# A change to a kernel

A Trainium2 kernel in raw Bass. Each change is traced through the code before it is run; then its result is given, and at the end why.

## The inputs

From the reference program:

~~~python
D_MODEL = 1024
BATCH = 1
SEQ = 512
DEPTH = 2
EPS = 1e-6
RWKV_HEADS = 8
RWKV_HEAD_DIM = 64
RWKV_DIM = RWKV_HEADS * RWKV_HEAD_DIM
DECAY_LORA = 64
AAA_LORA = 64
GATE_LORA = 160
RWKV_IN = 3 * RWKV_DIM + DECAY_LORA + AAA_LORA + GATE_LORA
GN_EPS = 64e-5
MLA_HEADS = 4
MLA_NOPE = 64
MLA_ROPE = 32
MLA_QK = MLA_NOPE + MLA_ROPE
MLA_V = 64
MLA_DIM = MLA_HEADS * MLA_V
Q_LORA = 192
KV_LORA = 128
MLA_IN = Q_LORA + KV_LORA + MLA_ROPE
ROPE_THETA = 10000.0
Q_BLOCK = 128
GMLP_GROUPS = 4
GMLP_GROUP_DIM = 64
GMLP_DIM = GMLP_GROUPS * GMLP_GROUP_DIM
CHUNK = 128
GMLP_IN = 2 * GMLP_DIM
N_IN = RWKV_IN + MLA_IN + GMLP_IN
D_MIX = RWKV_DIM + MLA_DIM + GMLP_DIM
MEM_TOKENS = 256
MEM_HEADS = 4
MEM_HEAD_DIM = 64
MEM_DIM = MEM_HEADS * MEM_HEAD_DIM
N_GROUPS = 4
EXPERTS_PER_GROUP = 8
N_EXPERTS = N_GROUPS * EXPERTS_PER_GROUP
TOP_K = 2
D_EXPERT = 512
MOE_BLOCK = 128
kernel_name = 'hybrid_rwkv7_mla_gmlp_memxattn_hmoe'
~~~

The reference program's inputs, by name, type and shape:

~~~text
x: float32 [1, 512, 1024]
mem: float32 [1, 256, 1024]
positions: int32 [1, 512]
norm_mix_g: float32 [2, 1024]
w_in: float32 [2, 1024, 2688]
shift_mu: float32 [2, 1824]
rwkv_w0: float32 [2, 512]
rwkv_w_up: float32 [2, 64, 512]
rwkv_a0: float32 [2, 512]
rwkv_a_up: float32 [2, 64, 512]
rwkv_g_up: float32 [2, 160, 512]
rwkv_k_k: float32 [2, 512]
rwkv_k_a: float32 [2, 512]
rwkv_r_k: float32 [2, 8, 64]
rwkv_ln_g: float32 [2, 512]
rwkv_ln_b: float32 [2, 512]
mla_q_norm_g: float32 [2, 192]
mla_w_uq: float32 [2, 192, 384]
mla_kv_norm_g: float32 [2, 128]
mla_w_ukv: float32 [2, 128, 512]
mla_q_g: float32 [2, 96]
mla_k_g: float32 [2, 96]
gmlp_v_norm_g: float32 [2, 256]
gmlp_ws: float32 [2, 4, 128, 128]
gmlp_b: float32 [2, 4, 128]
w_out: float32 [2, 1024, 1024]
mem_norm_g: float32 [1024]
mem_w_kv: float32 [1024, 512]
mem_k_g: float32 [64]
norm_mem_g: float32 [2, 1024]
mem_w_q: float32 [2, 1024, 256]
mem_q_g: float32 [2, 64]
mem_w_o: float32 [2, 256, 1024]
norm_ffn_g: float32 [2, 1024]
moe_w_group: float32 [2, 1024, 4]
moe_b_group: float32 [2, 4]
moe_w_expert: float32 [2, 1024, 32]
moe_b_expert: float32 [2, 32]
moe_w1: float32 [2, 32, 1024, 512]
moe_w3: float32 [2, 32, 1024, 512]
moe_w2: float32 [2, 32, 512, 1024]
~~~

## The kernel

This version passes the check below. Parts that the changes do not touch are left out, as marked.

~~~python
import numpy as np
import concourse.bass as bass
from concourse import mybir
from contextlib import ExitStack
F32 = mybir.dt.float32
I32 = mybir.dt.int32
ALU = mybir.AluOpType
ACT = mybir.ActivationFunctionType
AX = mybir.AxisListType.X
P = 128
DEPTH, SEQ, D = 2, 512, 1024
NT = SEQ // P
KD = D // P
MEM = 256
RC = 4
RH, RN = 8, 64
# ... lines 17 to 21 left out
CAP = 64
# ... lines 23 to 31 left out
TILE = [(P * (j % 4), P, j // 4, True) for j in range(15)] + [(384, 96, 3, False), (0, P, 4, False),
# ... lines 33 to 42 left out
class Chain:
    def __init__(self, sem):
        self.sem, self.n = sem, 0
    def on(self, eng):
        def step(ins):
            self.n += 1
            ins.then_inc(self.sem, 1)
            eng.wait_ge(self.sem, self.n)
        return step
def build(nc, xT_d, memT_d, pos_d, inv_d, colp_d, memcol_d, w_in_d, lora_d, gup_d, gup2_d, wuq_d, wukv_d, wsT_d,
          gb_d, w_out_d, wkv_d, wm_d, wr_d, br_d, we_d, out_d):
# ... lines 54 to 59 stand in the diff
        held = [ExitStack()]
        def sem(name):
            stage.append(held[0].enter_context(nc.semaphore(name)))
            return stage[-1]
# ... lines 64 to 76 left out
        s_yg1 = [ctx.enter_context(nc.semaphore(f"first_rows_gathered{i}")) for i in range(NT)]
        s_yg2 = [ctx.enter_context(nc.semaphore(f"second_rows_gathered{i}")) for i in range(NT)]
# ... lines 79 to 84 stand in the diff
            return layer_sems[-1]
        B = [ctx.enter_context(nc.psum_tensor(f"bank{i}", [P, 512], F32)) for i in range(8)]
        xT = sb("xT", [P, KD, SEQ])
# ... lines 88 to 90 left out
        ident = sb("ident", [P, P])
        ones_mean = sb("ones_mean", [P, P])
        ones = sb("ones", [P, P])
        head_sum = sb("head_sum", [P, P])
        head_mean = sb("head_mean", [P, P])
        head_centre = sb("head_centre", [P, P])
# ... lines 97 to 105 stand in the diff
        slot_iota = sb("slot_iota", [P, SEQ])
        slot0 = sb("slot0", [P, NE])
        epsc = sb("epsc", [P, 6])
# ... lines 109 to 135 left out
        def ring_view(unit, first, n):
            return ring[:, unit, first:first + n]
# ... lines 138 to 194 left out
        def root_by_tile(eng, out, src):
            for i in range(NT):
                rows = slice(32 * i, 32 * i + 32)
# ... lines 198 to 245 left out
        def combine_scale(eng, i, done):
            eng.wait_ge(s_yg1[i], 16 * done)
            eng.activation(yg[0][i], yg[0][i], ACT.Copy, scale=gate1[:, i:i + 1]).then_inc(s_cs, 1)
# ... lines 249 to 276 left out
        s_gc = sem("pool_const")
# ... lines 278 to 304 left out
        with nc.Block() as block:
            @block.sync
            def _(eng):
                eng.dma_start(memx, memT_d).then_inc(s_im, 16)
                eng.dma_start(memcol, memcol_d).then_inc(s_mc, 16)
                eng.dma_start(wkv, wkv_d).then_inc(s_ik, 16)
                eng.dma_start(smalli[:, 0:NT], pos_d).then_inc(s_in, 16)
                eng.dma_start(small[:, 0:HALF], inv_d).then_inc(s_in, 16)
                eng.dma_start(xT[:, :, :], xT_d).then_inc(s_ix, 16)
# ... lines 314 to 319 stand in the diff
                g = gch.on(eng)
                def fill(t, v):
                    g(eng.memset(t, v))
                def keep(t, pattern, base, cm, op, other):
                    g(eng.affine_select(out=t, in_=t, compare_op=op, fill=other, base=base, pattern=pattern,
                                        channel_multiplier=cm))
# ... lines 326 to 328 left out
                fill(ones_mean[:, :], 1.0 / D)
                fill(epsc[:, 0:1], EPS)
                fill(epsc[:, 1:2], GN_EPS)
# ... lines 332 to 337 stand in the diff
                    fill(t[0:64, 0:64], v)
                    fill(t[64:128, 64:128], v)
                g(eng.tensor_tensor(head_centre[:, :], ident[:, :], head_mean[:, :], ALU.subtract))
                eng.sem_inc(s_gc, 1)
# ... lines 342 to 344 left out
                keep(mask4[:, 0, :], [[-1, P]], 0, 1, ALU.is_gt, 0.0)
                keep(mask4[:, 1, :], [[1, P]], 0, -1, ALU.is_gt, 0.0)
                keep(mask4[:, 2, :], [[1, P]], 0, -1, ALU.is_ge, 0.0)
# ... lines 348 to 367 stand in the diff
                        fill(head_pick[64 * e:64 * e + 64, c, 2 * c + e:2 * c + e + 1], 1.0)
                fill(lat_pick[:, :, :], 0.0)
                fill(lat_pick[:, 0:2, 0:1], 1.0 / 192)
# ... lines 371 to 381 left out
            def _(eng):
# ... lines 383 to 410 left out
                eng.sem_inc(s_done, 1)
# ... lines 412 to 427 left out
            def _(eng):
                a = ach.on(eng)
                eng.wait_ge(s_gc, 1)
# ... lines 431 to 458 left out
            def _(eng):
# ... lines 460 to 471 left out
                eng.wait_ge(s_gc, 1)
# ... lines 473 to 484 left out
                eng.wait_ge(s_gc, 2)
# ... lines 486 to 491 left out
        for layer in range(DEPTH):
# ... lines 493 to 511 left out
            X1, X5 = [fours(ring_view(0, 2048 * z, 2048)) for z in range(2)]
            X2, X6 = [fours(ring_view(2, 2048 * z, 2048)) for z in range(2)]
            AT, bonus = [fours(ring_view(3, 2048 * z, 2048)) for z in range(2)]
            BT = fours(ring_view(5, 2048, 2048))
# ... lines 516 to 524 left out
            hf, kk_rs = ring[:, 5, 2048:2048 + P], ring[:, 5, 3072:3584]
            s_hg, s_kz = sem("head_give_ready"), sem("kk_factors_zeroed")
# ... lines 527 to 532 stand in the diff
                return ap.rearrange("p c (n t) -> p (c n) t", t=P)
# ... lines 534 to 539 stand in the diff
                    if layer:
                        load_columns(eng, lay)
                        eng.wait_ge(s_yg1[NT - 1], 16 * layer)
                        load_w_in(eng, lay, (1, 0, 2, 4, 5))
                    eng.dma_start(lora_w[:, :], lora_d[lay].rearrange("a p n -> p (a n)")).then_inc(s_par, 16)
                    eng.dma_start(gup_w[:, :], gup_d[lay].rearrange("a p n -> p (a n)")).then_inc(s_par, 16)
                    eng.dma_start(gup2_w[:, :], gup2_d[lay].rearrange("a p n -> p (a n)")).then_inc(s_par, 16)
                    eng.dma_start(wuq[:, :, :], wuq_d[lay].rearrange("a p k n -> p (a k) n")).then_inc(s_par, 16)
                    eng.dma_start(wukv[:, :], wukv_d[lay].rearrange("a p n -> p (a n)")).then_inc(s_par, 16)
# ... lines 549 to 554 stand in the diff
                    if layer:
                        combine_gather(eng, ys_d[0:NE * CAP, :])
                        scale_first(eng, layer)
                    g(eng.memset(shp[:, :, 0:1], 0.0))
                    g(eng.memset(head_give[:, :, :], 0.0))
                    for i in range(NT):
                        v = head_give[:, :, :].rearrange("p c (e n) -> p c e n", e=2)
                        g(eng.affine_select(out=v, in_=v, compare_op=ALU.not_equal, fill=1.0, base=-32 * i,
                                            pattern=[[-2, RC], [-1, 2], [0, RN]], channel_multiplier=1))
# ... lines 564 to 569 stand in the diff
                    def evict(n):
                        j = TILE_ORDER[n]
                        _, w, _, shifted = TILE[j]
                        eng.wait_ge(s_pj, n + 1)
                        if shifted:
                            m = sum(TILE[x][3] for x in TILE_ORDER[:n])
                            if m >= 2:
                                eng.wait_ge(s_sh, m - 1)
                            eng.activation(shp[:, m % 2, 1:SEQ + 1], B[n % 4][:, :], ACT.Copy).then_inc(s_pad, 1)
                        else:
                            eng.activation(dest[j][0:w, :], B[n % 4][0:w, :], ACT.Copy).then_inc(s_pad, 1)
# ... lines 581 to 602 left out
                    eng.wait_ge(s_col, 16 * layer + 16)
# ... lines 604 to 606 left out
                    eng.sem_inc(s_b5, 1)
# ... lines 608 to 621 left out
                    eng.activation(flat(kk_sq), flat(X1), ACT.Square).then_inc(s_b2, 1)
# ... lines 623 to 629 left out
                    eng.activation(flat(X6), flat(X6), ACT.Exp).then_inc(s_ex, 1)
                    eng.activation(flat(X3), flat(X5), ACT.Exp).then_inc(s_ex, 1)
                    eng.activation(fexp, fexp, ACT.Exp).then_inc(s_ex, 1)
                    evict(14)
                    eng.activation(flat(X2), flat(X5), ACT.Exp, scale=-1.0).then_inc(s_ex, 1)
                    evict(15)
                    eng.wait_ge(s_sh, 15)
# ... lines 637 to 643 stand in the diff
                        eng.activation(gv[:, i, :], B[(NTILE + i) % 4][:, 0:256], ACT.Copy)
                        eng.activation(kr[:, i, :], B[(NTILE + i) % 4][:, 256:288], ACT.Copy).then_inc(s_pad, 1)
                @block.vector
                def _(eng):
# ... lines 648 to 660 left out
                    eng.wait_ge(s_col, 16 * layer + 16)
# ... lines 662 to 684 left out
                    for c in range(RC):
                        eng.tensor_scalar(X1[:, c, :], kT[:, c, :], col("k_k", c), None, ALU.mult).then_inc(s_b1, 1)
# ... lines 687 to 708 left out
                    eng.tensor_tensor(flat(X6), flat(X5), flat(X3), ALU.subtract).then_inc(s_cr, 1)
# ... lines 710 to 712 left out
                    eng.wait_ge(s_ex, 1)
                    eng.wait_ge(s_pj, U3_DONE)
# ... lines 715 to 720 stand in the diff
                    v(last)
                    v(eng.tensor_tensor(flat(kT), flat(kT), flat(X6), ALU.mult))
# ... lines 723 to 736 stand in the diff
                @block.tensor
                def _(eng):
                    def lora_a():
# ... lines 740 to 746 left out
                    def lora_decay():
# ... lines 748 to 752 left out
                    def kk_sums():
# ... lines 754 to 756 left out
                    def kk_spread():
                        eng.wait_ge(s_hg, 1)
# ... lines 759 to 768 stand in the diff
                        keep_busy(B[7], 10, 4 * P)
                        for i in range(NT - 1):
# ... lines 771 to 780 left out
                    eng.wait_ge(s_w1, layer + 1)
# ... lines 782 to 785 left out
                    if layer:
                        token_means(eng, NT - 1, B[2 * NT - 2], s_xsq, s_xms)
# ... lines 788 to 794 stand in the diff
                        if n >= 4:
                            eng.wait_ge(s_pad, n - 3)
# ... lines 797 to 804 left out
                    eng.wait_ge(s_win[5], 16 * layer + 16)
                    for i in range(NT):
# ... lines 807 to 812 left out
                        if n in between:
                            between[n]()
# ... lines 815 to 821 stand in the diff
            T1j = ring_view(4, 1792, 1024).rearrange("p (h t) -> p h t", h=2 * RH)
            Wm = [ap.rearrange("p (h t) -> p h t", h=RH) for ap in (ring_view(4, 0, 512), h_flat[:, 3584:4096])]
# ... lines 824 to 836 left out
            s_bz, s_wb, s_kv = sem("state_blocks_zeroed"), sem("tril_ak_v"), sem("state_kv")
            s_wbc = sem("tril_ak_v_copied")
# ... lines 839 to 851 stand in the diff
                return ap.rearrange("p (a two j) -> p a two j", two=2, j=2 << L)[:, :, 1, :]
            def packed(ap, L):
                return ap.rearrange("p (h a j) -> p h a j", h=4, j=2 << L)
            def packed1(ap, L):
                return ap.rearrange("p (a j) -> p a j", j=2 << L)
            def four(ap):
# ... lines 858 to 874 stand in the diff
                        s, tok = n % 2, slice(n * P, (n + 1) * P)
# ... lines 876 to 878 left out
                    def out_local(n, m, Z):
                        s = n % 2
                        for c in range(RC):
                            for e in range(2):
                                rows = slice(64 * e, 64 * e + 64)
                                last = nc.tensor.matmul(B[6 + s][rows, c * P:(c + 1) * P], Z[:, c, rows],
                                                        big[s][:, 2 * c + e, m, :],
                                                        start=n == 0 and m == 3 and c == 0,
# ... lines 887 to 893 stand in the diff
                        for s in range(2):
                            n = n0 + s
                            tok = slice(n * P, (n + 1) * P)
                            for c in range(RC):
# ... lines 898 to 901 left out
                                for e in range(2):
                                    rows = slice(64 * e, 64 * e + 64)
# ... lines 904 to 909 left out
                                for m, (lt, rt) in enumerate(((kT, AT), (BT, rT), (kT, rT))):
                                    for e in range(2):
                                        rows = slice(64 * e, 64 * e + 64)
# ... lines 913 to 916 left out
                        eng.wait_ge(s_am, 2 * n0 + 4)
                        for s in range(2):
                            n = n0 + s
                            tok = slice(n * P, (n + 1) * P)
# ... lines 921 to 931 left out
                        if n0:
# ... lines 933 to 942 stand in the diff
                                    for R in HALVES:
                                        last = nc.tensor.matmul(packed1(B[q][R, i * 32:(i + 1) * 32], L),
                                                                big[q // 2][R, 4 * (q % 2) + i, 0, R],
# ... lines 946 to 956 stand in the diff
                                                                T1c[R, 4 * q + i, :], start=True, stop=True)
                                last.then_inc(s_u1, 1)
                        for s in range(2):
                            for h in range(RH):
                                last = nc.tensor.matmul(B[s][:, h * 64:(h + 1) * 64], big[s][:, h, 1, :],
# ... lines 962 to 968 stand in the diff
                                                           ident[0:64, 0:64])
                            last.then_inc(s_xt, 1)
                            for h in range(RH):
                                last = nc.tensor.matmul(B[2 + s][0:64, h * 64:(h + 1) * 64], big[s][64:128, h, 0, 0:64],
# ... lines 973 to 979 stand in the diff
                                                        T1j[0:64, RH * s + h, :], start=True, stop=True)
                            last.then_inc(s_u1, 1)
                        if n0 == 0:
                            eng.wait_ge(s_xz, 1)
# ... lines 984 to 990 stand in the diff
                                    last = nc.tensor.matmul(B[4][:, c * P:(c + 1) * P], AT[:, c, tok],
# ... lines 992 to 1002 left out
                            if n < NT - 1:
                                for h in range(RH):
                                    rows = slice(64 * (h % 2), 64 * (h % 2) + 64)
# ... lines 1006 to 1012 left out
                            if n < NT - 1:
                                for h in range(RH):
                                    rows = slice(64 * (h % 2), 64 * (h % 2) + 64)
# ... lines 1016 to 1020 left out
                            out_local(n, 2, fours(flat(Um))).then_inc(s_y, 1)
                            if n == 1:
                                eng.wait_ge(s_l1, 3)
                                eng.wait_ge(s_yc, 1)
                                for i in range(NT):
                                    t, rows = slice(i * P, (i + 1) * P), slice(32 * i, 32 * i + 32)
# ... lines 1027 to 1033 left out
                @block.gpsimd
                def _(eng):
# ... lines 1036 to 1055 stand in the diff
                        if n0:
                            eng.wait_ge(s_y, n0)
                        for s in range(2):
                            eng.wait_ge(s_a0, n0 + s + 1)
                            for e in range(2):
                                eng.activation(big[s].rearrange("p (c two) m t -> p two c m t", two=2)[:, e, :, 0, :],
                                               four(B[6 * s + e][:, :]), ACT.Copy).then_inc(s_am, 1)
                        for i in range(3 * n0, 3 * n0 + 6):
                            dst = (Vt, Bt, Kt)[i % 3][(i // 3) % 2]
                            eng.wait_ge(s_tr, i + 1)
                            eng.activation(dst, B[i % 2][:, :], ACT.Copy).then_inc(s_tc, 1)
# ... lines 1067 to 1075 left out
                        else:
                            eng.wait_ge(s_lc, 1)
                            eng.activation(lat, lat, ACT.Sqrt, bias=epsc[:, 0:1]).then_inc(s_l3, 1)
# ... lines 1079 to 1085 stand in the diff
                            last.then_inc(s_xe, 1)
                        for s in range(2):
                            eng.wait_ge(s_wb, n0 + s + 1)
                            eng.activation(flat(Wm[s]), B[s][:, :], ACT.Copy).then_inc(s_wbc, 1)
                        for s in range(2):
                            eng.wait_ge(s_xt, n0 + s + 1)
                            eng.activation(XLc[0:64, RH * s:RH * s + RH, :],
                                           B[4 + s][0:64, :].rearrange("p (h t) -> p h t", h=RH),
                                           ACT.Copy).then_inc(s_xc, 1)
                        for s in range(2):
                            n = n0 + s
                            eng.wait_ge(s_u, n + 1)
                            eng.activation(flat(Um), B[2][:, :], ACT.Copy).then_inc(s_uc, 1)
                            eng.wait_ge(s_y, n + 1)
                            eng.activation(rT[:, :, n * P:(n + 1) * P], fours(B[6 + s][:, :]), ACT.Copy).then_inc(s_yc, 1)
                @block.vector
                def _(eng):
                    v = vch.on(eng)
                    k = 0
                    for n0 in (0, 2):
# ... lines 1106 to 1110 left out
                        for s in range(2):
                            n = n0 + s
                            for h in range(RH):
                                g = RH * n + h
                                eng.wait_ge(s_g4, g // 2 + 1)
                                eng.tensor_tensor(big[s][:, h, 1:4, :],
# ... lines 1117 to 1126 stand in the diff
                            eng.transpose(quarter(XLc, q).rearrange("p h t -> p (h t)"),
                                          quarter(XUc, q).rearrange("p h t -> p (h t)")).then_inc(s_xd, 1)
                        if n0:
                            eng.wait_ge(s_lt, 1)
# ... lines 1131 to 1142 stand in the diff
                                if L < 4:
                                    x = odd(quarter(XUc, q), L)
                                    eng.tensor_tensor(x, packed(B[4 + q][:, 0:P], L), x, ALU.add).then_inc(s_xa, 1)
# ... lines 1146 to 1152 left out
                                last.then_inc(s_xa, 1)
                            if L < 4:
                                turn_blocks(3)
                        for s in range(2):
                            k += 1
                            eng.wait_ge(s_t1, k)
                            eng.tensor_copy(T1j[0:64, RH * s:RH * s + RH, :],
                                            B[2 + s][0:64, :].rearrange("p (h t) -> p h t", h=RH)).then_inc(s_tm, 1)
                        for s in range(2):
                            eng.wait_ge(s_u1, k - 1 + s)
                            eng.tensor_copy(XU[s][0:64, :, 64:128],
                                            B[6 + s][0:64, :].rearrange("p (h t) -> p h t", h=RH)).then_inc(s_xa, 1)
                        for s in range(2):
                            n = n0 + s
                            if n:
                                eng.wait_ge(s_w, n)
                                eng.wait_ge(s_wbc, n + 1)
                                eng.tensor_tensor(flat(Wm[s]), B[4][:, :], flat(Wm[s]), ALU.add).then_inc(s_wc, 1)
# ... lines 1171 to 1181 left out
                            else:
                                v(eng.tensor_copy(Stmp, kv))
                                eng.wait_ge(s_bz, 2)
# ... lines 1185 to 1195 left out
                            for e in range(2):
                                rows = slice(64 * e, 64 * e + 64)
# ... lines 1198 to 1253 left out
            def copy_probs(eng, n):
# ... lines 1255 to 1258 left out
                eng.activation(PT[h % 2][:, 0:i + 1, i * P:(i + 1) * P],
                               b_turned[n % 2][:, 0:(i + 1) * P].rearrange("p (j q) -> p j q", q=P),
                               ACT.Copy).then_inc(s_pc, 1)
            def mla_out(eng, h):
                rows = slice(64 * (h % 2), 64 * (h % 2) + 64)
                eng.wait_ge(s_pv, h + 1)
                eng.activation(hT[rows, 4 + h // 2, :], b_pv[h % 2][rows, :], ACT.Copy).then_inc(s_oc, 1)
# ... lines 1266 to 1279 left out
            def pv(eng, h):
                rows = slice(64 * (h % 2), 64 * (h % 2) + 64)
# ... lines 1282 to 1290 left out
            with nc.Block() as block:
                @block.sync
                def _(eng):
                    eng.dma_start(wsm, wsT_d[lay].rearrange("a p g n -> p (a g) n")).then_inc(s_gw, 16)
                    for half in range(2):
                        for c in range(2):
                            eng.dma_start(gbb[64 * half:64 * half + 64, c, :],
                                          gb_d[lay, 2 * c + half, :].broadcast_to([64, P])).then_inc(s_gb, 16)
                    eng.wait_ge(s_gn7, RC)
                    eng.dma_start(ring[:, 5, :], wm_d[lay].rearrange("a p n -> p (a n)")).then_inc(s_wm, 16)
                    eng.wait_ge(s_go, RC)
                    for z in range(2):
                        eng.dma_start(ring[:, 3 + z, :], w_out_d[lay, :, 4096 * z:4096 * z + 4096].rearrange("a p n -> p (a n)")
                                      ).then_inc(s_wo[z], 16)
                @block.gpsimd
                def _(eng):
                    eng.memset(gn_rs, 0.0).then_inc(s_gz, 1)
                    eng.wait_ge(s_gw, 16)
                    eng.tensor_tensor(wsm, wsm, mask4[:, 2:3, :].to_broadcast([P, 4, P]),
                                      ALU.mult).then_inc(s_ws, 1)
                    eng.wait_ge(s_gb, 64)
                    eng.wait_ge(s_ws, 1)
                    for c in range(2):
                        eng.wait_ge(s_gm2, c + 1)
                        eng.tensor_tensor(hT[:, 6 + c, :], hT[:, 6 + c, :], uT[:, c, :], ALU.mult).then_inc(s_gmo, 1)
                @block.tensor
                def _(eng):
# ... lines 1318 to 1409 left out
                def _(eng):
# ... lines 1411 to 1413 left out
                    def keep(c):
                        eng.activation(rT[:, c, :], B[c][:, :], ACT.Copy).then_inc(s_gn2, 1)
# ... lines 1416 to 1483 left out
                def _(eng):
# ... lines 1485 to 1614 left out
            def scores_x(eng, c):
# ... lines 1616 to 1618 left out
                for i in range(NT):
                    for e in range(2):
                        rows = slice(64 * e, 64 * e + 64)
# ... lines 1622 to 1709 left out
            gmax, gsum, m1, m2, ratio, _g1, _g2, idx, slot = [small[:, 4 * z:4 * z + 4] for z in range(9)]
# ... lines 1711 to 1797 left out
            with nc.Block() as block:
                @block.sync
                def _(eng):
# ... lines 1801 to 1855 left out
                def _(eng):
                    eng.wait_ge(s_wm, 16)
                    eng.tensor_tensor(wmq, wmq, colp[:, COLS["g_mem"]:COLS["g_mem"] + KD].unsqueeze(2)
                                      .to_broadcast([P, KD, 2 * P]), ALU.mult).then_inc(s_wq, 1)
                    eng.tensor_tensor(wr[:, :, :], wr[:, :, :], colp[:, COLS["g_ffn"]:COLS["g_ffn"] + KD].unsqueeze(2)
                                      .to_broadcast([P, KD, NG + NE]), ALU.mult).then_inc(s_wq, 1)
                @block.tensor
                def _(eng):
# ... lines 1864 to 2007 left out
                def _(eng):
# ... lines 2009 to 2060 left out
                def _(eng):
# ... lines 2062 to 2224 left out
            with nc.If(n_more > (1 if FINAL else 0)):
                with nc.Fori(1 if FINAL else 0, n_more) as j:
                    e = nc.values_load(smalli[0:1, bass.ds(16 + j, 1)], min_val=0, max_val=NE - 1)
                    b = nc.values_load(smalli[0:1, bass.ds(32 + j, 1)], min_val=1, max_val=SEQ // CAP - 1)
                    with nc.Block() as block:
                        @block.sync
                        def _(eng):
                            for j in range(3):
                                load_unit(eng, None, j, e, o_sem["w"])
                            eng.wait_ge(o_sem["w"], 48)
# ... lines 2235 to 2255 left out
                                                 stop=True).then_inc(o_sem["add"], 1)
                        @block.scalar
                        def _(eng):
                            eng.wait_ge(o_sem["g"], 1)
                            eng.activation(xr0, B[0][:, :], ACT.Copy).then_inc(o_sem["xr"], 1)
                            eng.wait_ge(o_sem["up"], 1)
                            eng.activation(hr[0], B[3][:, :], ACT.Copy).then_inc(o_sem["hr"], 1)
                            eng.wait_ge(o_sem["th"], 1)
                            eng.activation(sg[0], up_half(B[4], 0), ACT.Silu).then_inc(o_sem["sg"], 1)
                            eng.wait_ge(o_sem["spt"], 1)
                            eng.activation(spread, B[1][:, :], ACT.Copy).then_inc(o_sem["spc"], 1)
# ... lines 2267 to 2290 left out
                                eng.wait_ge(o_sem["add"], k + 1)
# ... lines 2292 to 2302 left out
            def _(eng):
                combine_gather(eng, ys_d)
            @block.scalar
            def _(eng):
                for i in range(NT):
                    combine_scale(eng, i, DEPTH)
            @block.vector
            def _(eng):
                combine_adds(eng, DEPTH)
            @block.tensor
            def _(eng):
                keep_busy(B[7], 10, 4 * P)
                for i in range(NT):
                    combine_flip(eng, i)
            @block.sync
            def _(eng):
                for i in range(NT):
                    eng.wait_ge(s_ca, 2 * i + 2)
                    eng.dma_start(out_d[:, :, i * P:(i + 1) * P], xT[:, :, i * P:(i + 1) * P]).then_inc(s_out, 16)
                eng.wait_ge(s_out, 16 * NT)
# ... lines 2323 to 2325 left out
    L = DEPTH
# ... lines 2327 to 2387 left out
~~~

## The check

Each version is built for the chip and then run in the instruction-level simulator with its race detector on. The run must end, and the outputs must be finite and agree with the reference within bounds. A version can fail by a data race, a semaphore race, a deadlock, NaN or inf, wrong values, a read of memory that it has not written, or a refusal by the build. The simulator fills memory that was never written with NaN and refuses most reads of bytes that still belong to an earlier tile. The race detector takes semaphore waits and drains, with what follows from them, as order. Queue order serves between TensorE's matmuls and transposes, except in the row-tile case below; on another engine it does not order a compute instruction's write after an earlier compute instruction's read, whatever the distance. It also counts as data races, when nothing orders them, two engines on one PSUM bank and 32-partition quadrant, reads included; two matmuls from different row tiles of one tiling mode into one bank and quadrant; and two Pool instructions in which different Q7 cores both read or both write the same 16 partitions, the cores being counted from each operand's start partition. A wait on an engine's compute instruction covers its earlier compute instructions. Most reads of SBUF or PSUM bytes last written under another tensor's name are refused, padding included.

## Change 1, to the kernel above

~~~diff
--- before.py
+++ after.py
@@ -54,6 +54,14 @@
     ctx = ExitStack()
     with ctx:
         ys_d = nc.dram_tensor("expert_rows", (NE * CAP + CAP, D), F32, kind="Internal").ap()
+        am_d = nc.dram_tensor("decay_products", (NT * RH, P + 1, P), F32, kind="Internal").ap()
+        li_d = nc.dram_tensor("block_inverses", (NT * RH, P + 1, P), F32, kind="Internal").ap()
+        HALVES = (slice(0, 64), slice(64, P))
+        def diagonal_blocks(mat, z):
+            step = 16 * P + 16
+            return bass.AP(mat.tensor, z * P * step, [[step, P], [P, 16], [1, 16]])
+        def diagonal_halves(mat, R, m0, m1):
+            return mat[m0:m1, R, R].rearrange("m i j -> i m j")
         def sb(name, shape, dt=F32):
             return ctx.enter_context(nc.sbuf_tensor(name, shape, dt))
         stage = []
@@ -79,6 +87,7 @@
         s_win = [ctx.enter_context(nc.semaphore(f"w_in_loaded{c}")) for c in range(6)]
         s_col = ctx.enter_context(nc.semaphore("columns_loaded"))
         s_w1 = ctx.enter_context(nc.semaphore("first_weights_scaled"))
+        s_lz = ctx.enter_context(nc.semaphore("block_inverses_blanked"))
         layer_sems = []
         def layer_sem(name):
             layer_sems.append(ctx.enter_context(nc.semaphore(name)))
@@ -97,9 +106,8 @@
         before = sb("before", [P, P])
         mask4 = sb("mask4", [P, 4, P])
         causal = sb("causal", [P, P])
-        pair = sb("pair", [P, 32])
-        eye = sb("eye", [P, 64])
-        lvl = sb("lvl", [P, 5, 32])
+        lvl = sb("lvl", [P, 2, 32])
+        zero64 = sb("zero64", [P, 64])
         scan_keep = sb("scan_keep", [P, SEQ])
         head_pick = sb("head_pick", [P, RC, 32])
         lat_pick = sb("lat_pick", [P, 3, 32])
@@ -314,6 +322,10 @@
                 load_w_in(eng, slice(0, 1), (3,))
                 load_columns(eng, slice(0, 1))
                 load_w_in(eng, slice(0, 1), (1, 0, 2, 4, 5))
+                eng.wait_ge(s_gc, 1)
+                for R in HALVES:
+                    eng.dma_start(diagonal_halves(li_d, R, 0, NT * RH),
+                                  zero64[R, :].unsqueeze(1).to_broadcast([64, NT * RH, 64])).then_inc(s_lz, 16)
                 eng.wait_ge(s_in, 16 * 2)
             @block.gpsimd
             def _(eng):
@@ -332,6 +344,7 @@
                 fill(epsc[:, 2:3], 0.0)
                 fill(epsc[:, 3:5], EPS / D)
                 fill(epsc[:, 5:6], EPS * EPS)
+                fill(zero64[:, :], 0.0)
                 eng.sem_inc(s_gc, 1)
                 for t, v in ((head_sum, 1.0), (head_mean, 1.0 / RN)):
                     fill(t[:, :], 0.0)
@@ -348,20 +361,14 @@
                 keep(mask4[:, 3, :], [[1, P]], 0, -1, ALU.is_ge, 0.0)
                 fill(causal[:, :], 0.0)
                 keep(causal[:, :], [[-1, P]], 0, 1, ALU.is_ge, -BIG)
-                wide = ring_view(5, 3584, 384).rearrange("p (l t) -> p l t", l=6)
-                fill(wide[:, 5, :], 0.0)
-                keep(wide[:, 5, :], [[-2, 64]], -1, 1, ALU.not_equal, 1.0)
-                fill(wide[:, 0:5, :], 1.0)
-                for L in range(5):
-                    b = 2 << L
-                    v = wide[:, L, :].rearrange("p (a j) -> p a j", j=b)
+                wide = ring_view(5, 3584, 128).rearrange("p (l t) -> p l t", l=2)
+                fill(wide[:, :, :], 1.0)
+                for l, b in enumerate((16, 32)):
+                    v = wide[:, l, :].rearrange("p (a j) -> p a j", j=b)
                     keep(v, [[-2 * b, 64 // b], [0, b]], 0, 1, ALU.is_ge, 0.0)
                     keep(v, [[2 * b, 64 // b], [0, b]], b, -1, ALU.is_gt, 0.0)
-                for R in (slice(0, 64), slice(64, P)):
-                    odd = slice(R.start // 2, R.stop // 2)
-                    g(eng.tensor_copy(lvl[R, :, :], wide[R, 0:5, odd]))
-                    g(eng.tensor_copy(pair[R, :], wide[R, 5, odd]))
-                    g(eng.tensor_copy(eye[R, :], ident[R, R]))
+                for R in HALVES:
+                    g(eng.tensor_copy(lvl[R, :, :], wide[R, :, R.start // 2:R.stop // 2]))
                 fill(head_pick[:, :, :], 0.0)
                 for c in range(RC):
                     for e in range(2):
@@ -527,6 +534,14 @@
             s_wp, s_ap, s_th, s_ta = sem("decay_lora"), sem("a_lora"), sem("decay_tanh"), sem("a_tanh")
             s_cr, s_ex, s_bp, s_bs, s_el = (sem("cum_ready"), sem("decay_exps"), sem("bonus_product"),
                                             sem("bonus_summed"), sem("elementwise_done"))
+            s_ab, s_ea, s_eac = sem("a_and_b_ready"), sem("a_halves_done"), sem("a_halves_copied")
+            s_ao, s_ai, s_bm = sem("a_halves_stored"), sem("a_blocks_loaded"), sem("a_blocks_masked")
+            s_lb, s_lo = sem("blocks_inverted"), sem("block_inverses_stored")
+            s_li = [sem(f"inverse_start_loaded{z}") for z in range(2)]
+            a_half = ring_view(0, 2048, 2048).rearrange("p (m j) -> p m j", j=64)
+            a_blk, l_blk = [ring_view(2, 2048 + 512 * z, 512).rearrange("p (z r c) -> p z r c", z=2, r=16)
+                            for z in range(2)]
+            blk_t = ring_view(2, 3072, 112)
             def flat(ap):
                 return ap.rearrange("p c t -> p (c t)")
             def chunks(ap):
@@ -534,6 +549,11 @@
             NTILE = len(TILE_ORDER)
             PLACE = {j: n for n, j in enumerate(TILE_ORDER)}
             R_DONE, K_DONE, V_DONE, U3_DONE = PLACE[3] + 1, PLACE[7] + 1, PLACE[11] + 1, PLACE[15] + 1
+            XLc = ring_view(2, 3072, 1024).rearrange("p (h t) -> p h t", h=2 * RH)
+            def load_starts(eng, z):
+                for R in HALVES:
+                    eng.dma_start(XLc[R, :, :], diagonal_halves(li_d, R, 2 * RH * z, 2 * RH * z + 2 * RH)
+                                  ).then_inc(s_li[z], 16)
             with nc.Block() as block:
                 @block.sync
                 def _(eng):
@@ -549,6 +569,22 @@
                     eng.dma_start(wr[:, :, :], wr_d[lay].rearrange("a p k n -> p (a k) n")).then_inc(s_par, 16)
                     eng.dma_start(brb[:, :], br_d[lay].broadcast_to([P, NG + NE])).then_inc(s_par, 16)
                     eng.wait_ge(s_par, 16 * NPAR)
+                    eng.wait_ge(s_eac, NT)
+                    for R in HALVES:
+                        eng.dma_start(diagonal_halves(am_d, R, 0, NT * RH), a_half[R, :, :]).then_inc(s_ao, 16)
+                    eng.wait_ge(s_ao, 32)
+                    eng.wait_ge(s_bp, 1)
+                    for z in range(2):
+                        eng.dma_start(a_blk[:, z, :, :].rearrange("p r c -> p (r c)"),
+                                      diagonal_blocks(am_d, z)).then_inc(s_ai, 16)
+                    if not layer:
+                        eng.wait_ge(s_lz, 32)
+                    eng.wait_ge(s_lb, 1)
+                    for z in range(2):
+                        eng.dma_start(diagonal_blocks(li_d, z),
+                                      l_blk[:, z, :, :].rearrange("p r c -> p (r c)")).then_inc(s_lo, 16)
+                    eng.wait_ge(s_lo, 32)
+                    load_starts(eng, 0)
                 @block.gpsimd
                 def _(eng):
                     g = gch.on(eng)
@@ -564,6 +600,11 @@
                     eng.sem_inc(s_hg, 1)
                     eng.wait_ge(s_bs, 1)
                     eng.memset(kk_rs, 0.0).then_inc(s_kz, 1)
+                    eng.wait_ge(s_ai, 32)
+                    g(eng.affine_select(out=l_blk, in_=a_blk, compare_op=ALU.is_gt, fill=0.0, base=0,
+                                        pattern=[[0, 2], [1, 16], [-1, 16]], channel_multiplier=0))
+                    eng.affine_select(out=l_blk, in_=l_blk, compare_op=ALU.not_equal, fill=1.0, base=0,
+                                      pattern=[[0, 2], [1, 16], [-1, 16]], channel_multiplier=0).then_inc(s_bm, 1)
                 @block.scalar
                 def _(eng):
                     a = ach.on(eng)
@@ -637,7 +678,14 @@
                     eng.activation(gd, gd, ACT.Tanh, scale=0.5)
                     a(eng.activation(sg2, t14[0:32, :], ACT.Tanh, scale=0.5))
                     eng.sem_inc(s_b8, 1)
-                    for n in range(16, NTILE):
+                    evict(16)
+                    for z in range(2):
+                        eng.wait_ge(s_ea, z + 1)
+                        for e in range(2):
+                            eng.activation(a_half.rearrange("p (z m e) j -> p z e m j", z=2, e=2)[:, z, e],
+                                           B[4 + 2 * z + e][:, :].rearrange("p (m j) -> p m j", j=64),
+                                           ACT.Copy).then_inc(s_eac, 1)
+                    for n in range(17, NTILE):
                         evict(n)
                     for i in range(NT):
                         eng.wait_ge(s_pj, NTILE + i + 1)
@@ -715,6 +763,8 @@
                     v(eng.scalar_tensor_tensor(out=flat(AT), in0=flat(X1), scalar=-1.0, in1=flat(X6),
                                                op0=ALU.mult, op1=ALU.mult))
                     v(eng.tensor_tensor(flat(X1), flat(X1), flat(X4), ALU.mult))
+                    eng.wait_ge(s_ex, 4)
+                    eng.tensor_tensor(flat(BT), flat(X1), flat(X2), ALU.mult).then_inc(s_ab, 1)
                     for c in range(RC):
                         last = eng.tensor_scalar(X6[:, c, :], X4[:, c, :], col("k_a", c), half0[:, 8 + c:9 + c],
                                                  ALU.mult, ALU.add)
@@ -723,14 +773,20 @@
                     for c in range(RC):
                         eng.scalar_tensor_tensor(out=X4[:, c, :], in0=rT[:, c, :], scalar=col("r_k", c),
                                                  in1=kT[:, c, :], op0=ALU.mult, op1=ALU.mult).then_inc(s_bp, 1)
-                    eng.wait_ge(s_ex, 4)
                     eng.wait_ge(s_bp, 4)
-                    v(eng.tensor_tensor(flat(BT), flat(X1), flat(X2), ALU.mult))
                     v(eng.tensor_tensor(flat(kT), flat(kT), flat(X2), ALU.mult))
                     v(eng.tensor_tensor(flat(rT), flat(rT), flat(X3), ALU.mult))
                     eng.wait_ge(s_b8, 1)
                     v(eng.tensor_scalar(gd, gd, 0.5, 0.5, ALU.mult, ALU.add))
                     v(eng.tensor_scalar(sg2, sg2, 0.5, 0.5, ALU.mult, ALU.add))
+                    eng.wait_ge(s_bm, 1)
+                    for j in range(1, 15):
+                        left, below = 15 - j, slice(j + 1, 16)
+                        t = blk_t[:, 0:2 * left * j].rearrange("p (z i c) -> p z i c", z=2, i=left)
+                        v(eng.tensor_tensor(t, l_blk[:, :, below, j:j + 1].to_broadcast([P, 2, left, j]),
+                                            l_blk[:, :, j:j + 1, 0:j].to_broadcast([P, 2, left, j]), ALU.mult))
+                        v(eng.tensor_tensor(l_blk[:, :, below, 0:j], l_blk[:, :, below, 0:j], t, ALU.add))
+                    eng.sem_inc(s_lb, 1)
                     for c in range(RC):
                         eng.wait_ge(s_bs, 2 + c)
                         v(eng.tensor_tensor(bonus[:, c, :], B[4 + c][:, :], vT[:, c, :], ALU.mult))
@@ -759,10 +815,24 @@
                         eng.wait_ge(s_b4, 1)
                         for c in range(RC):
                             heads_given(B[4 + c], c, kk_rs).then_inc(s_b7, 1)
+                    def early_a():
+                        eng.wait_ge(s_ab, 1)
+                        for z in range(2):
+                            for m in range(RH):
+                                n, c = 2 * z + m // RC, m % RC
+                                for e in range(2):
+                                    rows = slice(64 * e, 64 * e + 64)
+                                    for R in HALVES:
+                                        tok = slice(n * P + R.start, n * P + R.stop)
+                                        last = nc.tensor.matmul(B[4 + 2 * z + e][R, m * 64:(m + 1) * 64],
+                                                                AT[rows, c, tok], BT[rows, c, tok], start=True,
+                                                                stop=True)
+                            last.then_inc(s_ea, 1)
                     def bonus_sums():
                         eng.wait_ge(s_kn, 1)
                         for c in range(RC):
                             eng.wait_ge(s_bp, c + 1)
+                            eng.wait_ge(s_eac, c + 1)
                             nc.tensor.matmul(B[4 + c][:, :], head_sum[:, :], X4[:, c, :], start=True,
                                              stop=True).then_inc(s_bs, 1)
                     if layer:
@@ -788,7 +858,7 @@
                     else:
                         nc.tensor.matmul(B[3][:, :], ones_mean[:, :], xsum, start=True, stop=True).then_inc(s_x0, 1)
                     first_products(2, KD).then_inc(s_pj, 1)
-                    between = {5: lora_a, 6: lora_decay, 10: kk_sums, 11: kk_spread, NTILE + 1: bonus_sums}
+                    between = {5: lora_a, 6: lora_decay, 10: kk_sums, 11: kk_spread, 16: early_a, NTILE + 1: bonus_sums}
                     for n, j in list(enumerate(TILE_ORDER))[1:]:
                         u0, w, unit, _s = TILE[j]
                         eng.wait_ge(s_win[unit], 16 * layer + 16)
@@ -815,7 +885,6 @@
             big = [ring[:, n, :].rearrange("p (h m t) -> p h m t", h=RH, m=4) for n in range(2)]
             XU = [ring_view(2, 1024 * n, 1024).rearrange("p (h t) -> p h t", h=RH) for n in range(2)]
             XUc = ring_view(2, 2048, 1024).rearrange("p (h t) -> p h t", h=2 * RH)
-            XLc = ring_view(2, 3072, 1024).rearrange("p (h t) -> p h t", h=2 * RH)
             h_flat = hT[:, :, :].rearrange("p k t -> p (k t)")
             Vt, Bt, Kt = [[h_flat[:, 512 * (3 * n + q):512 * (3 * n + q) + 512] for n in range(2)] for q in range(3)]
             T1c = ring_view(4, 1280, 512).rearrange("p (h t) -> p h t", h=2 * RH)
@@ -839,13 +908,12 @@
             s_tr, s_tc = sem("chunk_transposed"), sem("chunk_copied")
             s_g4, s_gm = sem("products_done"), sem("products_masked")
             s_a0, s_am = sem("a_products_done"), sem("a_products_kept")
-            s_xi, s_xz = sem("inverse_start_by_pool"), sem("inverse_zeroed")
+            s_xz = sem("inverse_zeroed")
             s_x0, s_xt, s_xc = sem("inverse_start"), sem("inverse_flipped"), sem("inverse_flip_copied")
             s_xd, s_xe = sem("inverse_flipped_by_dve"), sem("inverse_diagonal_copied")
             s_t1, s_tm, s_u1, s_xa = sem("level_a"), sem("level_a_masked"), sem("level_b"), sem("level_added")
             s_w, s_wc, s_u, s_uc = sem("w_done"), sem("w_copied"), sem("u_done"), sem("u_copied")
             s_y, s_yc, s_st, s_stc = sem("y_done"), sem("y_copied"), sem("state_done"), sem("state_kept")
-            HALVES = (slice(0, 64), slice(64, P))
             def odd(ap, L):
                 return ap.rearrange("p h (a two j) -> p h a two j", two=2, j=2 << L)[:, :, :, 1, :]
             def odd1(ap, L):
@@ -858,17 +926,15 @@
                 return ap.rearrange("p (h t) -> p h t", h=4)
             def quarter(ap, q):
                 return ap[:, 4 * q:4 * q + 4, :]
-            def start_block(eng, step, s):
-                for R in HALVES:
-                    step(eng.tensor_tensor(even(XLc[R, RH * s:RH * s + RH, :]), even(big[s][R, :, 0, R]),
-                                           pair[R, :].unsqueeze(1).to_broadcast([64, RH, 32]), ALU.mult))
-                x = even(XLc[:, RH * s:RH * s + RH, :])
-                return eng.tensor_tensor(x, x, even1(eye[:, :]).unsqueeze(1).to_broadcast([P, RH, 32]), ALU.add)
-            def even(ap):
-                return ap.rearrange("p h (a two) -> p h a two", two=2)[:, :, :, 0]
-            def even1(ap):
-                return ap.rearrange("p (a two) -> p a two", two=2)[:, :, 0]
+            LEVELS = (3, 4)
+            NL = len(LEVELS)
+            ADDED = 4 * NL + 2
             with nc.Block() as block:
+                @block.sync
+                def _(eng):
+                    eng.wait_ge(s_u1, ADDED)
+                    load_starts(eng, 1)
+                    eng.wait_ge(s_li[1], 32)
                 @block.tensor
                 def _(eng):
                     def out_state(n):
@@ -887,7 +953,7 @@
                                                         stop=m == 2 and c == RC - 1)
                         return last
                     for n0 in (0, 2):
-                        turned, levels = 16 * (n0 // 2), 22 * (n0 // 2)
+                        turned, levels = 4 * (NL - 1) * (n0 // 2), ADDED * (n0 // 2)
                         if n0:
                             eng.wait_ge(s_wbc, 2)
                             eng.wait_ge(s_stc, 2)
@@ -933,10 +999,10 @@
                             nc.tensor.transpose(B[6][:, 0:P], lat_rows, ident[:, :]).then_inc(s_lt, 1)
                         eng.wait_ge(s_tc, 3 * n0 + 6)
                         eng.wait_ge(s_gm, RH * n0 + 2 * RH)
-                        for L in range(5):
+                        for l, L in enumerate(LEVELS):
                             for q in range(4):
-                                if L:
-                                    eng.wait_ge(s_xa, levels + 4 * (L - 1) + q + 1)
+                                if l:
+                                    eng.wait_ge(s_xa, levels + 4 * (l - 1) + q + 1)
                                 else:
                                     eng.wait_ge(s_x0, n0 + q // 2 + 1)
                                 for i in range(4):
@@ -946,11 +1012,11 @@
                                                                 odd1(XUc[R, 4 * q + i, :], L), start=True, stop=True)
                                 last.then_inc(s_t1, 1)
                             for q in range(4):
-                                eng.wait_ge(s_tm, levels + 4 * L + q + 1)
-                                if n0 and not L and q == 2:
+                                eng.wait_ge(s_tm, levels + 4 * l + q + 1)
+                                if n0 and not l and q == 2:
                                     eng.wait_ge(s_lc, 1)
-                                if L:
-                                    eng.wait_ge(s_xd, turned + 4 * (L - 1) + q + 1)
+                                if l:
+                                    eng.wait_ge(s_xd, turned + 4 * (l - 1) + q + 1)
                                 for i in range(4):
                                     for R in HALVES:
                                         last = nc.tensor.matmul(B[4 + q][R, i * 32:(i + 1) * 32], XLc[R, 4 * q + i, :],
@@ -962,7 +1028,7 @@
                                                         Vt[s][:, h * 64:(h + 1) * 64], start=True, stop=True)
                             last.then_inc(s_wb, 1)
                         for s in range(2):
-                            eng.wait_ge(s_xa, levels + 16 + 2 * (s + 1))
+                            eng.wait_ge(s_xa, levels + 4 * (NL - 1) + 2 * (s + 1))
                             eng.wait_ge(s_xe, n0 + s + 1)
                             for h in range(RH):
                                 last = nc.tensor.transpose(B[4 + s][0:64, h * 64:(h + 1) * 64], XU[s][0:64, h, 0:64],
@@ -973,7 +1039,7 @@
                                                         XU[s][64:128, h, 64:128], start=True, stop=True)
                             last.then_inc(s_t1, 1)
                         for s in range(2):
-                            eng.wait_ge(s_tm, levels + 20 + s + 1)
+                            eng.wait_ge(s_tm, levels + 4 * NL + s + 1)
                             eng.wait_ge(s_xc, n0 + s + 1)
                             for h in range(RH):
                                 last = nc.tensor.matmul(B[6 + s][0:64, h * 64:(h + 1) * 64], XLc[0:64, RH * s + h, :],
@@ -984,7 +1050,7 @@
                         for s in range(2):
                             n = n0 + s
                             tok = slice(n * P, (n + 1) * P)
-                            eng.wait_ge(s_xa, levels + 20 + (s + 1))
+                            eng.wait_ge(s_xa, levels + 4 * NL + (s + 1))
                             if n:
                                 eng.wait_ge(s_stc, n)
                                 for c in range(RC):
@@ -1036,20 +1102,10 @@
                     eng.memset(STb[0], 0.0).then_inc(s_bz, 1)
                     eng.memset(STb[1], 0.0).then_inc(s_bz, 1)
                     g = gch.on(eng)
-                    for n0 in (0, 2):
-                        if n0:
-                            eng.wait_ge(s_xa, 22)
-                        for R in HALVES:
-                            g(eng.tensor_copy(XLc[R, :, :].rearrange("p h (a two) -> p h a two", two=2)[:, :, :, 1],
-                                              eye[R, :].rearrange("p (a two) -> p a two", two=2)[:, :, 1]
-                                              .unsqueeze(1).to_broadcast([64, 2 * RH, 32])))
-                        eng.wait_ge(s_am, 2 * n0 + 2)
-                        start_block(eng, g, 0).then_inc(s_xi, 1)
-                        eng.wait_ge(s_xi, n0 // 2 + 1)
-                        if n0 == 0:
-                            g(eng.memset(XU[0][64:128, :, 0:64], 0.0))
-                            g(eng.memset(XU[1][64:128, :, 0:64], 0.0))
-                            eng.sem_inc(s_xz, 1)
+                    eng.wait_ge(s_bz, 2)
+                    g(eng.memset(XU[0][64:128, :, 0:64], 0.0))
+                    g(eng.memset(XU[1][64:128, :, 0:64], 0.0))
+                    eng.sem_inc(s_xz, 1)
                 @block.scalar
                 def _(eng):
                     for n0 in (0, 2):
@@ -1079,7 +1135,7 @@
                             eng.wait_ge(s_gs, 1)
                             eng.activation(g_rs, g_rs, ACT.Sqrt, scale=1.0 / RN, bias=epsc[:, 0:1]).then_inc(s_l3, 1)
                         for s in range(2):
-                            eng.wait_ge(s_xa, 22 * (n0 // 2) + 12 + 2 * (s + 1))
+                            eng.wait_ge(s_xa, ADDED * (n0 // 2) + 4 * (NL - 2) + 2 * (s + 1))
                             for R in HALVES:
                                 last = eng.activation(XU[s][R, :, R.start:R.start + 32],
                                                       XUc[R, RH * s:RH * s + RH, 0:32], ACT.Copy)
@@ -1117,10 +1173,8 @@
                                                   B[2 + g % 4][:, 0:3 * P].rearrange("p (m t) -> p m t", m=3),
                                                   mask4[:, 1:4, :], ALU.mult).then_inc(s_gm, 1)
                                 if s and h == 5:
-                                    eng.wait_ge(s_xi, n0 // 2 + 1)
+                                    eng.wait_ge(s_li[n0 // 2], 32)
                                     start_flip(0).then_inc(s_x0, 1)
-                        eng.wait_ge(s_am, 2 * n0 + 4)
-                        v(start_block(eng, v, 1))
                         start_flip(1).then_inc(s_x0, 1)
                         def turn_blocks(q):
                             eng.wait_ge(s_xa, k - 3 + q)
@@ -1131,12 +1185,12 @@
                             eng.tensor_copy(lat.rearrange("p (i j) -> p i j", j=2),
                                             B[6][:, 0:P].rearrange("p (i s) -> p i s", s=32)[:, :, 0:2]
                                             ).then_inc(s_lc, 1)
-                        for L in range(5):
+                        for l, L in enumerate(LEVELS):
                             for q in range(4):
                                 k += 1
                                 eng.wait_ge(s_t1, k)
                                 eng.tensor_tensor(quarter(T1c, q), four(B[q][:, 0:P]),
-                                                  lvl[:, L, :].unsqueeze(1).to_broadcast([P, 4, 32]),
+                                                  lvl[:, l, :].unsqueeze(1).to_broadcast([P, 4, 32]),
                                                   ALU.mult).then_inc(s_tm, 1)
                             for q in range(4):
                                 eng.wait_ge(s_u1, k - 3 + q)
~~~

### Trace

1. The diff in order.
   - New DRAM tensors `am_d` and `li_d`, (32, 129, 128) each, with two access-pattern helpers.
   - Semaphore `s_lz`. `pair` and `eye` go, `lvl` shrinks to 2 levels, `zero64` is new.
   - First block: sync zeroes the `li_d` halves after `s_gc`; Pool fills `zero64` and builds two level masks.
   - Projection stage: ten semaphores, `a_half` (ring 0, 2048 on), `a_blk`/`l_blk` (ring 2, 2048:3072), `blk_t` (ring 2, 3072:3184), `XLc` defined earlier, `load_starts`.
   - Sync stores A, loads diagonal blocks, stores inverses, loads `XLc`; Pool masks; ACT copies banks 4 to 7; DVE forms `BT` earlier and inverts; PE gains `early_a`.
   - Chunk stage: `LEVELS=(3,4)`, `ADDED=10`, new semaphore constants, a sync queue, Pool start work removed.

2. DRAM geometry. The block step is 16*128+16 = 2064, and one matrix takes 129*128 = 16512 = 8*2064. Partition p of pass z therefore names block p%8 of matrix 16z+p//8. The last element is at 255*2064+15*128+15, below 32*16512 = 528384. Blocks 0 to 3 lie in the first 64x64 half and 4 to 7 in the second, so every loaded byte of `am_d` was stored by the half DMAs. For `li_d` the halves are zeroed first, then the diagonals written, then exactly the halves read. No unwritten byte is read.

3. Who orders `zero64` and `s_lz`? `fill(zero64...)` waits on its own Pool step before `eng.sem_inc(s_gc, 1)`, and sync waits `s_gc >= 1`. Two DMAs give 32; `wait_ge(s_lz, 32)` precedes the diagonal stores. The Trainium skill's DMA page says that only the full count means landed, and the wait is for the full count.

4. `BT` moves up. It covers ring 5, 2048:4096, which includes `kk_rs` (3072:3584). Can PE still be reading `kk_rs`? `AT` is made from the normalised `X1`, which needs the `kk_spread` products in banks 4 to 7; the reading lines are left out, but that value cannot exist before `s_b7`. Inputs: `X1` closed by `v(...)`, `X2` by `s_ex >= 4`. ACT issues that fourth exp after `evict(14)`, and no printed line there waits on later DVE work. `hf` is used in left-out lines only; the printed later lines do not name it.

5. `early_a`. Banks are B[4+2z+e]; e fixes the row tile, so each bank sees one row tile, with R selecting column tiles. Eight m of 64 columns make 512. The output has AT time on the partition, matching the lower-triangular form that the old start took. Matrix index: n=2z+m//4, c=m%4, so z*16+2m+e = 8n+2c+e, matching "(z m e)". For z=1, m=5, e=1: 16+10+1 = 27 = 8*3+2*1+1. Old bank readers precede `s_ab` by data dependence.

6. ACT copies write `a_half`, formerly `X5`. Its last reader is the exp into `X2`; that exp leads to `s_ex` 4, `s_ab`, PE, `s_ea`, ACT. The write-after-read is thus ordered by semaphores. `s_eac` counts banks 4,5,6,7 as 1,2,3,4, and `bonus_sums` waits `s_eac >= c+1` before B[4+c]. `s_pad` is untouched, so tile counts hold. ACT does `evict(16)` before waiting `s_ea`; PE at n=16 needs `s_pad >= 13` and DVE needs only earlier work, so no cycle follows.

7. Sync waits `s_eac` 4, stores, waits 32, then `s_bp` 1 before writing `a_blk` in the old `X6`. The last `X6` read is the `kT` multiply inside `v`, before any `s_bp`. Both loads feed `s_ai` = 32 before Pool. Masking keeps r-c > 0 and then puts 1 where r=c; l_blk is written separately from a_blk.

8. Inversion. j=1: left 14, rows 2:16, X[i,0] += A[i,1]X[1,0]. j=7: t needs 2*8*7 = 112, exactly `blk_t`. j=14: left 1, row 15. Column j is only changed by steps above j, so it still holds A, and row j is finished when used. This is forward substitution for (I-A)^-1. Every step waits. Operands have three free dimensions, which the Trainium skill's DVE pages give for the two-tensor layout. `s_lb` follows, and `XLc` overwrites `blk_t` only after it and `s_lo` 32.

9. Is the flattened `[128,256]` side against the `[128,16,16]` DRAM pattern acceptable? Element counts and order agree. No printed rule of the builder refuses it; this remains an unknown. Each run is 16 fp32, 2048 per DMA, far under 65,535 per engine.

10. Does `s_li[0]` survive into the next block? It comes from `sem`, whose stage boundaries are left out. No printed line closes the stage between the blocks, lines 824 to 836 being unseen.

11. Counts in the chunk stage. Levels add 8, plus 2 = 10. `s_u1`: 4+4+2 = 10. DVE k: 4, 8, 10, then 20. `turned` is 4, as only L=3 turns. `s_xa` waits: 4+2(s+1) = 6, 8 before the flips; 8+s+1 = 9, 10 before W; ACT's `XUc` copy 2, 4 after L=3. `s_tm` 9, 10. Second pass adds 10 throughout. Masks b=16 and 32 are L=3 and 4.

12. Removed Pool waits. The reload of `XLc` waits `s_u1 >= 10`. The last readers are the PE products incrementing it, and PE had already waited `s_xd` (DVE writer) and `s_xc` (ACT writer). `start_flip(0)` waits `s_li` 32, covering both halves and the later `start_flip(1)`. `XUc` is rewritten after PE's reads by the same route, and ACT's reads are covered by `s_xe`, waited on by PE. Off-diagonal 32-blocks are zero, so DVE block transposes stay right. The `XU` zeroing still precedes `s_xz`.

13. Weighing. Algebra, aliases and all counters agree. The riskiest new access is the DMA rewrite of `XLc` for the second pair of chunks, closed by `eng.wait_ge(s_u1, ADDED)`. Remaining doubt is the DMA shape form and the unseen stage boundary. The forecast is that it passes.

Verdict before the run: it passes the check (chance of passing: 77 in 100).

### Result

The version passed the check. It also gave the right result on a Trainium2 chip.

## Why change 1 passed

A near version failed with a data race:

~~~text
RaceCondition: Serialization hazard (Pool instruction with Q7 core 4 writing SBUF partitions 64-79 then Pool instruction with Q7 core 0 writing SBUF partitions 64-79): the earlier instruction is Pool instruction #70 and engine Pool is only synchronized with Pool instructions through #68 when the current instruction issues; two Q7 cores both reading, or both writing, the same 16 SBUF partitions at the same time can corrupt data and hang the Pool engine (seen on trn2 hardware). Make the Pool engine wait for the earlier instruction's completion before it issues the current one.
Earlier instruction:
[cut]
~~~

From that version to this one:

~~~diff
--- before.py
+++ after.py
@@ -1103,4 +1103,5 @@
                     eng.memset(STb[1], 0.0).then_inc(s_bz, 1)
                     g = gch.on(eng)
+                    eng.wait_ge(s_bz, 2)
                     g(eng.memset(XU[0][64:128, :, 0:64], 0.0))
                     g(eng.memset(XU[1][64:128, :, 0:64], 0.0))
~~~

The weakest place is Pool's own queue in the chunk stage. The change removes the Pool work on `XLc`, so the memsets of `STb[0]` and `STb[1]` now stand directly before `g(eng.memset(XU[0][64:128, :, 0:64], 0.0))`.

Q7 cores are counted from the operand's start partition. A memset that starts at partition 0 has core 4 write partitions 64-79; one that starts at 64 has core 0 write them. The near version's message reports exactly this pair, core 4 then core 0. Its earlier instruction, #70, is likely the memset of `STb[1]`, since Pool was synchronized only through #68. The message's text is cut before it names the operands.

The STb memsets increment `s_bz` but are not steps of `g`, so nothing else makes Pool wait for them. `eng.wait_ge(s_bz, 2)` does, and it is the only line that differs. The rule comes from the message and the check. The GPSIMD page of the Trainium skill agrees that consecutive Pool instructions are no barrier between Q7 cores.

In the kernel before the change, the first `g(eng.tensor_copy(XLc[R, ...` on the lower half came between. It starts at partition 0, and its wait covered the earlier memsets before any operand started at 64.

The counters agree too: `ADDED` is 10 for `s_xa` and `s_u1`, and `s_li[0]` and `s_li[1]` each reach 32.

The trace in hindsight. The forecast was right. Steps 11 and 12 carried it, with the level counters and the `XLc` reload. The real risk was missed: step 12 covers Pool with "The `XU` zeroing still precedes `s_xz`" and never sets the start-64 memset against the STb memsets or names `eng.wait_ge(s_bz, 2)`. Step 4 rested on left-out lines for the `kk_rs` readers, and step 10 on the unseen stage boundary. The pass settles the builder's acceptance of the DMA shapes in step 9. For step 10 it shows that no fault arose there in the simulator.

To carry over. When Pool work is removed, check each pair of Pool instructions that become neighbours. If their operands start at different partitions and both read or both write the same 16 partitions, find a wait that covers the earlier one's completion, or an explicit drain, between them.
